# A change to a kernel

A Trainium2 kernel in Tile. Each change is traced through the code before it is run; then its result is given, and at the end why.

## The inputs

From the reference program:

~~~python
D_MODEL = 1024
BATCH = 1
SEQ = 2048
DEPTH = 1
DEC_BATCH = 1
DEC_SEQ = 64
PAST_LEN = 4096
CHUNK = 64
QBLK = 128
SB_HEADS = 8
SB_HEAD_DIM = 128
SB_WIDTH = SB_HEADS * SB_HEAD_DIM
POOL_WINDOWS = (2, 4, 8, 16)
POOL_GROUPS = len(POOL_WINDOWS)
POOL_WIDTH = D_MODEL
POOL_GROUP_DIM = POOL_WIDTH // POOL_GROUPS
POOL_BUF = max(POOL_WINDOWS) - 1
IN_COLS = 4 * SB_WIDTH + 2 * POOL_WIDTH + 2 * D_MODEL
EPS = 1e-6
kernel_name = "stickbreak_pool_gated_hybrid_step"
_drawn_inputs = setup_inputs
def setup_inputs(seed: int = 0) -> dict:
    key = jax.random.key(seed)
    ks = jax.random.split(key, 13)
    f = jnp.float32
    nrm = lambda k, s, sc: jax.random.normal(k, s, f) * sc
    return {
        "x_prompt": nrm(ks[0], (BATCH, SEQ, D_MODEL), 1.0),
        "x_sample": nrm(ks[1], (DEC_BATCH, DEC_SEQ, D_MODEL), 1.0),
        "cache_k": nrm(ks[2], (DEPTH, DEC_BATCH, PAST_LEN, SB_HEADS, SB_HEAD_DIM), 1.0),
        "cache_v": nrm(ks[3], (DEPTH, DEC_BATCH, PAST_LEN, SB_HEADS, SB_HEAD_DIM), 1.0),
        "state_pool": nrm(ks[4], (DEPTH, DEC_BATCH, POOL_BUF, POOL_WIDTH), 1.0),
        "norm_g": 1.0 + nrm(ks[5], (DEPTH, D_MODEL), 0.05),
        "w_in": nrm(ks[6], (DEPTH, D_MODEL, IN_COLS), D_MODEL ** -0.5),
        "w_pool": nrm(ks[7], (DEPTH, POOL_GROUPS, POOL_GROUP_DIM, POOL_GROUP_DIM), POOL_GROUP_DIM ** -0.5),
        "pool_scale": 1.0 + nrm(ks[8], (DEPTH, POOL_WIDTH), 0.1),
        "w_br_a": nrm(ks[9], (DEPTH, SB_WIDTH, D_MODEL), SB_WIDTH ** -0.5),
        "w_br_b": nrm(ks[10], (DEPTH, POOL_WIDTH, D_MODEL), POOL_WIDTH ** -0.5),
        "w_out": nrm(ks[11], (DEPTH, D_MODEL, D_MODEL), D_MODEL ** -0.5),
        "final_g": 1.0 + nrm(ks[12], (D_MODEL,), 0.05),
    }
def setup_inputs(seed=0):
    import zlib
    import numpy as np
    out = dict(_drawn_inputs(seed))
    spreads = {}
    factors = {'cache_k': 5.235}
    for name, (base, spread) in spreads.items():
        noise = np.random.default_rng([zlib.crc32(name.encode()), seed]).standard_normal(out[name].shape)
        drawn = base * np.exp(spread * noise) if base else spread * noise
        out[name] = __import__('jax').numpy.asarray(drawn.astype(out[name].dtype))
    for name, factor in factors.items():
        out[name] = (out[name] * factor).astype(out[name].dtype)
    return out
~~~

## The kernel

This version passes the check below. Parts that the changes do not touch are left out, as marked.

~~~python
from contextlib import ExitStack
import concourse.bass as bass
import concourse.tile as tile
from concourse import bass_utils, mybir
from concourse.masks import make_identity
from concourse._compat import with_exitstack
F32 = mybir.dt.float32
F32R = mybir.dt.float32r
AF = mybir.ActivationFunctionType
ALU = mybir.AluOpType
PSUM = bass.MemoryType.PSUM
DRAM = bass.MemoryType.DRAM
P = 128
D = 1024
KT = D // P
# ... lines 16 to 18 left out
DEC = 64
PAST = 4096
RA = SEQ // 2 + DEC
# ... lines 22 to 26 left out
SCALE = DH ** -0.5
NEG = -1e30
OFF_Q, OFF_K, OFF_V, OFF_GA, OFF_U, OFF_GB, OFF_M = (i * 1024 for i in range(7))
GROUPS_A = ((0, 512), (512, 256), (768, 320))
GROUPS_B = ((0, 512), (512, 512))
FINE_A = ((0, 256), (256, 256), (512, 256), (768, 320))
FINE_B = ((0, 256), (256, 256), (512, 256), (768, 256))
NR = 352
WFORMS = ("b11", "b21", "t2", "t1", "t3", "b22", "t4")
@with_exitstack
def kernel_body(
    ctx: ExitStack,
    tc: tile.TileContext,
    x_prompt, x_sample, cache_k, cache_v, state_pool, norm_g, w_in, w_pool,
    pool_scale, w_br_a, w_br_b, w_out, final_g,
# ... lines 42 to 47 stand in the diff
    kp, vp = k_prompt[0, 0], v_prompt[0, 0]
    ksm, vsm = k_sample[0, 0], v_sample[0, 0]
    win = w_in[0]
    dram = ctx.enter_context(tc.tile_pool(name="dram", bufs=1, space=DRAM))
    aT_d = dram.tile([D, R], F32, name="aT_d")
    bT_d = dram.tile([D, R], F32, name="bT_d")
    gb_d = dram.tile([D, R], F32, name="gb_d")
    sm_d = dram.tile([2 * D, R], F32, name="sm_d")
    mp_d = dram.tile([D, R], F32, name="mp_d")
    m_d = dram.tile([D, R], F32, name="m_d")
    tw_d = dram.tile([3, 4, D // 2, D // 2], F32, name="tw_d")
    const = ctx.enter_context(tc.tile_pool(name="const", bufs=1))
    ident = const.tile([P, P], F32, name="ident")
    make_identity(nc, ident)
    identr = const.tile([P, P], F32R, name="identr")
    rstd = const.tile([P, 17], F32, name="rstd")
    def split(hi, lo, src, eng=None):
        if eng == "v":
            nc.vector.tensor_copy(hi, src)
        else:
            nc.scalar.copy(hi, src)
        (nc.gpsimd if eng == "g" else nc.vector).tensor_tensor(lo, src, hi.bitcast(F32), op=ALU.subtract)
    def rsqrt_of_mean(out, ss, tmp):
        v = tmp[0]
        nc.vector.tensor_scalar(v, ss, 1.0 / D, EPS, op0=ALU.mult, op1=ALU.add)
        nc.scalar.activation(tmp[1], v, AF.Sqrt)
        nc.vector.reciprocal(out, tmp[1])
        nc.vector.tensor_tensor(tmp[1], out, out, op=ALU.mult)
        nc.vector.tensor_tensor(tmp[1], tmp[1], v, op=ALU.mult)
        nc.vector.tensor_scalar(tmp[1], tmp[1], -0.5, 1.5, op0=ALU.mult, op1=ALU.add)
        nc.vector.tensor_tensor(out, out, tmp[1], op=ALU.mult)
# ... lines 79 to 83 left out
    clock = [0.0]
    waiting = []
    def mm_ns(n):
        return max(107.0, n * 0.4167)
    def defer(delay, fn):
        waiting.append((clock[0] + delay, fn))
    def settle(final=False):
        for w in [w for w in waiting if final or w[0] <= clock[0]]:
            waiting.remove(w)
            clock[0] += w[1]() or 0.0
    def run(*gens):
        gens = [[g, t, 0.0] for g, t in gens if g is not None]
        while gens:
            g = min(gens, key=lambda x: x[2] / x[1])
            try:
                ns = next(g[0])
                g[2] += ns
                clock[0] += ns
            except StopIteration:
                gens.remove(g)
            settle()
    def chain(*gs):
        for g in gs:
            yield from g
    def take(gen, ns):
        t = 0.0
        while t < ns:
            try:
                d = next(gen)
            except StopIteration:
                return
            t += d
            yield d
    with ExitStack() as front:
        pool = front.enter_context(tc.tile_pool(name="front", bufs=1, side="left"))
        psum = front.enter_context(tc.tile_pool(name="fpsum", bufs=2, space=PSUM))
        sidex = ExitStack()
        side = sidex.enter_context(tc.tile_pool(name="side", bufs=1, side="right"))
        attx = ExitStack()
        attp = attx.enter_context(tc.tile_pool(name="attp", bufs=1, side="right"))
        def stage(name):
            return side.tile([P, 528], F32, name=name, tag="st", bufs=4)
        def outgoing(name):
            return pool.tile([P, 512], F32, name=name, tag="out", bufs=3)
        mask2 = side.tile([P, DEC], F32R, name="mask2")
        ident2 = side.tile([P, DEC], F32, name="ident2")
        pscale = side.tile([P, KT], F32, name="pscale")
        icnt = side.tile([P, 16], F32, name="icnt")
        hist = side.tile([P, KT, BUF], F32, name="hist")
        shist = side.tile([P, KT, BUF], F32, name="shist")
        ss = pool.tile([P, 17], F32, name="ss")
        sq = [pool.tile([P, 17], F32, name=f"sq{i}") for i in range(2)]
        nc.vector.memset(ss, 1.0)
        nc.scalar.activation(sq[0], ss, AF.Sqrt)
        hhi = pool.tile([P, KT, RA], F32R, name="hhi")
        hlo = pool.tile([P, KT, RA], F32R, name="hlo")
        def square_sum(c, b, m, xt):
            jk = attp.tile([P, 528], F32, name="jk", tag="be", bufs=8)
            acc = pool.tile([P, 1], F32, name="acc", tag="acc", bufs=4)
            nc.scalar.activation(jk[0:m, 0:512], xt[0:m, 0:512], AF.Square,
                                 accum_out=ss[0:m, c:c + 1] if b == 0 else acc[0:m])
            if b == 1:
                nc.vector.tensor_tensor(ss[0:m, c:c + 1], ss[0:m, c:c + 1], acc[0:m], op=ALU.add)
        def root(c0, n):
            rsqrt_of_mean(rstd[:, c0:c0 + n], ss[:, c0:c0 + n], [t[:, c0:c0 + n] for t in sq])
        def load_x(half, i, b, t):
# ... lines 150 to 205 stand in the diff
                    xt = stage("xs")
                    load_x(1, i, b, xt)
                    square_sum(9 + i, b, P, xt)
                yield 1.0
            root(9, 8)
        def build_h1(i0, i1):
            gain = norm_gain()
            for i in range(i0, i1):
                for b in range(2):
                    xt = attp.tile([P, 528], F32, name="xb", tag="be", bufs=8)
# ... lines 216 to 233 stand in the diff
                    for k in range(KT):
                        nc.tensor.matmul(ps[:, 0:n], whi[:, k], hhi[:, k, c0:c0 + n], start=k == 0, stop=False)
                        nc.tensor.matmul(ps[:, 0:n], whi[:, k], hlo[:, k, c0:c0 + n], start=False, stop=False)
                        nc.tensor.matmul(ps[:, 0:n], wlo[:, k], hhi[:, k, c0:c0 + n], start=False, stop=k == KT - 1)
                        if k == KT - 1:
                            evac(g, c0, n, ps)
                        if k % 2:
                            yield 6 * mm_ns(n)
        def groups_of(half):
            return GROUPS_A if half == 0 else GROUPS_B
        def slab_ns(half):
            return 24 * sum(mm_ns(n) for _, n in groups_of(half))
        def gate_evac(half, dst, row, silu):
            def evac(g, c0, n, ps):
                s = outgoing("sgm")
                nc.scalar.activation(s[:, 0:n], ps[:, 0:n], AF.Sigmoid)
                if silu:
                    nc.vector.tensor_tensor(s[:, 0:n], ps[:, 0:n], s[:, 0:n], op=ALU.mult)
                r0 = half * RA + c0
                nc.sync.dma_start(dst[row:row + P, r0:r0 + n], s[:, 0:n])
# ... lines 254 to 258 left out
        def pool_group(half, gi):
            w = WINDOWS[gi]
            groups = groups_of(half)
            parts, gates = {}, {}
            wraw = pool.tile([P, 2, 256], F32, name="wraw", tag="raw", bufs=3)
            nc.sync.dma_start(wraw, w_pool[0, gi].rearrange("(k p) c -> p k c", p=P))
            wphi = side.tile([P, 2, 256], F32R, name="wphi")
            wplo = side.tile([P, 2, 256], F32R, name="wplo")
            split(wphi, wplo, wraw)
            def pooled(hi, lo, t0, n, ext, start):
                cur, width = ext, 1
                while width < w:
                    nxt = side.tile([P, 528], F32, name=f"s{2 * width}")
                    c0 = BUF - w + 2 * width
                    nc.vector.tensor_tensor(nxt[:, c0:BUF + n], cur[:, c0:BUF + n],
                                            cur[:, c0 - width:BUF + n - width], op=ALU.add)
                    cur, width = nxt, width * 2
                b0 = w if start else 0
                if start:
                    nc.vector.tensor_tensor(cur[:, BUF:BUF + w], cur[:, BUF:BUF + w], icnt[:, 0:w], op=ALU.mult)
                    nc.vector.tensor_tensor(cur[:, BUF:BUF + w], cur[:, BUF:BUF + w], ext[:, BUF:BUF + w],
                                            op=ALU.subtract)
                res = cur[:, BUF + b0:BUF + n]
                nc.vector.scalar_tensor_tensor(res, res, 1.0 / w, ext[:, BUF + b0:BUF + n],
                                               op0=ALU.mult, op1=ALU.subtract)
                split(hi[:, t0:t0 + n], lo[:, t0:t0 + n], cur[:, BUF:BUF + n])
            def evac_u(s):
                c = gi * 2 + s
                def evac(g, c0, n, ps):
                    hi = side.tile([P, 512], F32R, name="phi", tag="qhi", bufs=3)
                    lo = side.tile([P, 512], F32R, name="plo", tag="qlo", bufs=3)
# ... lines 290 to 309 left out
                    if s == 1:
                        for t in range(2):
                            row, r0 = (gi * 2 + t) * P, half * RA + c0
# ... lines 313 to 317 left out
            def mapped(g, c0, n, s):
# ... lines 319 to 322 left out
                for k in range(2):
                    hi, lo = parts[k, g]
# ... lines 325 to 331 left out
                return 6 * mm_ns(n)
            yield from proj(groups, [(OFF_U + (gi * 2 + s) * P, evac_u(s)) for s in range(2)])
        def tail_out(c, src, dst):
            tr = psum.tile([P, 512], F32, name="tr")
            nc.tensor.transpose(tr[0:BUF, 0:P], src, ident)
            t = side.tile([P, P], F32, name="tl", tag="sgs", bufs=2)
            nc.scalar.copy(t[0:BUF], tr[0:BUF, 0:P])
            nc.sync.dma_start(dst[0, 0, :, c * P:(c + 1) * P], t[0:BUF])
            return 107.0
        def constants():
            nc.vector.tensor_copy(identr, ident)
            mtmp = side.tile([P, P], F32, name="mtmp", tag="sgs", bufs=2)
# ... lines 344 to 346 left out
            for src, dst in ((mtmp, mask2), (ident, ident2)):
                nc.vector.tensor_copy(dst[0:DEC], src[0:DEC, 0:DEC])
                nc.vector.tensor_copy(dst[DEC:P], src[DEC:P, DEC:P])
            for i in range(16):
                nc.gpsimd.memset(icnt[:, i:i + 1], 1.0 / (i + 1))
        def load_state():
            nc.sync.dma_start(pscale, pool_scale[0].rearrange("(c p) -> p c", p=P))
            sts = []
            for b in range(2):
                sts.append(stage("spool"))
                nc.sync.dma_start(sts[b][0:BUF, 0:512], state_pool[0, 0, :, b * 512:(b + 1) * 512])
            def turned():
                tr = psum.tile([P, 512], F32, name="tr")
                for c in range(KT):
                    nc.tensor.transpose(tr[:, c * 16:c * 16 + BUF], sts[c // 4][0:BUF, c % 4 * P:(c % 4 + 1) * P],
                                        ident[0:BUF, 0:BUF])
                nc.vector.tensor_copy(shist, tr[:, 0:P].rearrange("p (c b) -> p c b", c=KT)[:, :, 0:BUF])
# ... lines 364 to 371 left out
        def kchunk():
            return (attp.tile([P, 512], F32R, name="khi", tag="khi", bufs=4),
                    attp.tile([P, 512], F32R, name="klo", tag="klo", bufs=4))
        def vchunk():
            t = attp.tile([P, 2, 512], F32R, name="v", tag="v", bufs=4)
            return t[:, 0], t[:, 1]
        def natural(src, rows, dst):
            tr = psum.tile([P, 512], F32, name="tr")
            nt = (rows + P - 1) // P
            m = min(rows, P)
            for j in range(nt):
                nc.tensor.transpose(tr[0:m, j * P:(j + 1) * P], src[:, j * m:(j + 1) * m], ident)
            nat = outgoing("nat")
            nc.scalar.copy(nat[0:m, 0:nt * P], tr[0:m, 0:nt * P])
            for t in dst:
# ... lines 387 to 393 stand in the diff
            c0h = half * 2
            def staged(g, c0, n, ps):
                st = stage("kst")
                nc.scalar.copy(st[:, 0:n], ps[:, 0:n])
                return st, min(n, 1024 - c0), c0 // 512, c0 % 512
            def spill(kind, c, o, src):
                if half == 0:
                    if o == 0:
                        kvd[kind, hd, c] = dram.tile([P, 512], F32, name=f"{kind}d{hd}_{c}")
                    n = src.shape[-1]
                    nc.sync.dma_start(kvd[kind, hd, c][:, o:o + n], src)
            def evac_k(g, c0, n, ps):
                st, npr, c, o = staged(g, c0, n, ps)
                if o == 0:
                    out["k"][c0h + c] = kchunk()
                khi, klo = out["k"][c0h + c]
                split(khi[:, o:o + npr], klo[:, o:o + npr], st[:, 0:npr], "v")
                spill("k", c, o, st[:, 0:npr])
                if npr < n:
                    nc.sync.dma_start(sk_d[hd], st[:, npr:n])
                def rows():
                    r0 = half * 1024 + c0
                    natural(st[:, 0:npr], npr, [kp[r0:r0 + npr, hd, :]])
                    if npr < n:
                        natural(st[:, npr:n], DEC, [ksm[:, hd, :]])
                    return n * 0.85
                defer(6500 if fine else 2500, rows)
            def evac_v(g, c0, n, ps):
# ... lines 422 to 425 left out
                def rows():
                    r0 = half * 1024 + c0
                    nat = natural(st[:, 0:npr], npr, [vp[r0:r0 + npr, hd, :]])
                    split(vhi[:, o:o + npr], vlo[:, o:o + npr], nat[:, 0:npr], "v")
                    spill("v", c, o, nat[:, 0:npr])
                    if npr < n:
                        natural(st[:, npr:n], DEC, [vsm[:, hd, :], sv_d[hd]])
                    return n * 0.85
                defer(6500 if fine else 2500, rows)
            def evac_q(g, c0, n, ps):
                npr = min(n, 1024 - c0)
                blk, b0 = c0h + c0 // 512, c0 % 512
                if b0 == 0:
                    out["q"][blk] = (side.tile([P, 512], F32R, name="qhi", tag="qhi", bufs=3),
                                     side.tile([P, 512], F32R, name="qlo", tag="qlo", bufs=3))
                qhi, qlo = out["q"][blk]
                split(qhi[:, b0:b0 + npr], qlo[:, b0:b0 + npr], ps[:, 0:npr])
                if npr < n:
                    t = side.tile([P, P], F32, name="qsm", tag="sgs", bufs=2)
                    nc.scalar.copy(t[:, 0:DEC], ps[:, npr:n])
                    nc.sync.dma_start(sq_d[hd], t[:, 0:DEC])
            def evac_g(g, c0, n, ps):
                npr = min(n, 1024 - c0)
                blk, b0 = c0h + c0 // 512, c0 % 512
                if b0 == 0:
                    turn[0] += 1
                    out["g"][blk] = side.tile([P, 528], F32, name="sga", tag=f"s{2 << turn[0] % 4}")
                t = out["g"][blk][:, b0:b0 + npr]
                nc.scalar.activation(t, ps[:, 0:npr], AF.Sigmoid)
                nc.vector.tensor_tensor(t, ps[:, 0:npr], t, op=ALU.mult)
                if npr < n:
                    t = side.tile([P, P], F32, name="gsm", tag="sgs", bufs=2)
                    nc.scalar.activation(t[:, 0:DEC], ps[:, npr:n], AF.Sigmoid)
# ... lines 459 to 469 stand in the diff
            nc.gpsimd.affine_select(out=t, in_=t, compare_op=ALU.is_gt, fill=fill, base=0,
                                    pattern=[[-1, P]], channel_multiplier=1)
        def weights_of_block(z, off, carry, diag=False, be=None):
            if be is None:
                be = attp.tile([P, 528], F32, name="be", tag="be", bufs=8)
            om = attp.tile([P, 513], F32, name="om", tag="om", bufs=3)
            nc.scalar.activation(om[:, off:512], z[:, off:512], AF.Sigmoid, scale=-SCALE)
            nc.scalar.activation(be[:, off:512], z[:, off:512], AF.Sigmoid, scale=SCALE)
            if carry is None:
                nc.gpsimd.memset(om[:, 512:513], 1.0)
            else:
                nc.gpsimd.tensor_copy(om[:, 512:513], carry)
            if diag:
                strictly_causal(om[:, 384:512], 1.0)
                strictly_causal(be[:, 384:512], 0.0)
            rev = om[:, off:513][:, ::-1]
            nc.vector.tensor_tensor_scan(rev, rev, rev, 1.0, op0=ALU.mult, op1=ALU.bypass)
            nxt = attp.tile([P, 1], F32, name="carry", tag="carry", bufs=10)
            nc.gpsimd.tensor_copy(nxt, om[:, off:off + 1])
            nc.vector.tensor_tensor(be[:, off:512], be[:, off:512], om[:, off + 1:513], op=ALU.mult)
            return be, nxt
        def split_weights():
            t = attp.tile([P, 2, 512], F32R, name="a", tag="a", bufs=2)
            return t[:, 0], t[:, 1]
        class Stream:
            def __init__(self, half):
                self.half = half
                self.units = [(hd, qb, c, i) for hd in range(H) for qb in (2 * half + 1, 2 * half)
                              for c in range(qb, -1, -1) for i in range(4)]
                self.n = 0
                self.be = {}
                self.carry = {}
                self.split = {}
                self.att = {}
            def head_ns(self, hd):
                return sum(3 * mm_ns(P * (i + 1)) + (4 - i) * 109 + 3 * mm_ns(P * (4 - i)) if c == qb else 1732.0
                           for h_, qb, c, i in self.units if h_ == hd)
            def scores(self, n):
                hd, qb, c, i = self.units[n]
                out = heads[self.half, hd]
                diag = c == qb
                for cc in range(2 * self.half - 1, -1, -1):
                    if cc in out["k"]:
                        continue
                    for kind, chunk in (("k", kchunk), ("v", vchunk)):
                        raw = attp.tile([P, 512], F32, name=f"{kind}back", tag=f"{kind}raw", bufs=2)
                        nc.sync.dma_start(raw, kvd[kind, hd, cc])
                        out[kind][cc] = chunk()
                        split(*out[kind][cc], raw, "g")
                khi, klo = out["k"][c]
# ... lines 520 to 522 left out
                z = psum.tile([P, 512], F32, name="z")
# ... lines 524 to 530 left out
            def transposes(self, n):
                hd, qb, c, j = self.units[n]
                i0 = j if c == qb else 0
                tr = psum.tile([P, 512], F32, name="tr")
                for i in range(i0, 4):
                    be, off = self.be[hd, qb, c, i]
# ... lines 537 to 541 left out
            def products(self, n):
                hd, qb, c, j = self.units[n]
                vhi, vlo = heads[self.half, hd]["v"][c]
                ahi, alo = self.split.pop(n)
                first, last = c == qb and j == 0, c == 0 and j == 3
                if first:
                    self.acc = psum.tile([P, 512], F32, name="att")
# ... lines 549 to 571 left out
        def sample_stream():
# ... lines 573 to 576 left out
            def keys(n):
# ... lines 578 to 600 left out
                raws = []
                for e in range(2):
                    raw = attp.tile([P, 2, 2 * P], F32, name="kraw", bufs=2)
# ... lines 604 to 606 left out
                for hh in range(2):
                    tr = psum.tile([P, 512], F32, name="tr")
# ... lines 609 to 614 left out
            def scores(n):
# ... lines 616 to 622 left out
                be = attp.tile([P, 528], F32, name="be", tag="be", bufs=8)
                for hh in range(2):
                    khi, klo = ks[hh]
# ... lines 626 to 635 left out
                for e in range(1 if new else 2):
                    raw = attp.tile([P, 2, 2 * P], F32, name="vraw", bufs=2)
# ... lines 638 to 650 left out
            def transposes(n):
                hp, c = units[n]
                be, off, vs = st[n]
                m = DEC if c == NEW else P
                nt = (512 - off) // m
                tr = psum.tile([P, 512], F32, name="tr")
# ... lines 657 to 659 left out
                split(a[0:m, 0:nt, :, 0, :], a[0:m, 0:nt, :, 1, :],
                      tr[0:m, 0:nt * P].rearrange("p (j h q) -> p j h q", j=nt, h=2))
                st[n] = (a, vs, m, nt)
                return nt * 109.0
            def products(n):
                hp, c = units[n]
                a, vs, m, nt = st.pop(n)
                if c == NEW:
                    accs[0] = psum.tile([P, 512], F32, name="att")
# ... lines 669 to 675 left out
                if c == 0:
                    parts = []
                    for hh in range(2):
                        o = side.tile([P, P], F32, name="as", tag="sgs", bufs=2)
                        nc.scalar.copy(o, acc[:, hh * 256:hh * 256 + P])
                        nc.vector.tensor_tensor(o, acc[:, hh * 256 + P:(hh + 1) * 256], o, op=ALU.add)
                        parts.append(o)
                    def done():
                        tr = psum.tile([P, 512], F32, name="tr")
                        for hh in range(2):
                            nc.tensor.matmul(tr[:, hh * DEC:(hh + 1) * DEC], parts[hh], ident2, start=True, stop=True)
                        o2 = outgoing("as2")
                        nc.vector.tensor_tensor(o2[:, 0:P], tr[:, 0:P], gs[hp].rearrange("p h q -> p (h q)"),
                                                op=ALU.mult)
# ... lines 690 to 694 left out
                return nt * 2 * mm_ns(256)
            end = len(units)
            for n in range(-1, end + 2):
                if n + 1 < end:
                    yield from keys(n + 1)
                if 0 <= n < end:
                    yield scores(n)
                if 0 <= n - 1 < end:
                    yield transposes(n - 1)
                if 0 <= n - 2 < end:
                    yield products(n - 2)
        SAMPLE_NS = 32 * 3070.0 + 4 * 1500.0
        def heads_phase(half, first):
            att = Stream(half)
            pns = 4 * slab_ns(half)
            run((first, pns))
            for hd in range(H - 1):
                run((att.steps(hd), att.head_ns(hd)), (head_proj(half, hd + 1), pns),
                    (stats1(), 8.0) if half == 0 and hd == 2 else (None, 0))
                if half == 0 and hd == 2:
# ... lines 715 to 729 stand in the diff
        run((tail_att, tail_ns), (chain(*[proj(GROUPS_A, [branch_gate(0, c)]) for c in range(2)]), 2 * pns))
        rest = []
        for g in range(4):
            rest += [proj(GROUPS_A, [branch_gate(0, c)]) for c in (2 * g, 2 * g + 1) if c > 1]
            rest.append(proj(GROUPS_A, [merge_gate(0, 3 * g)]))
            rest.append(pool_group(0, g))
            rest += [proj(GROUPS_A, [merge_gate(0, 3 * g + i)]) for i in (1, 2)]
        rest += [proj(GROUPS_A, [merge_gate(0, c)]) for c in range(12, 2 * KT - 2)]
        run((sample_stream(), SAMPLE_NS), (chain(*rest), 28.0 * pns))
        fin = proj(GROUPS_A, [merge_gate(0, c) for c in (2 * KT - 2, 2 * KT - 1)])
        run((take(fin, 48 * mm_ns(512) - 1), 1.0))
        run((fin, 2 * 24 * (mm_ns(256) + mm_ns(320))), (build_h1(0, 4), 8 * 436.0))
        settle(True)
        first = head_proj(1, 0, True)
        run((take(first, 2 * fine_ns - 1), 2 * fine_ns), (build_h1(4, 8), 8 * 436.0))
        tail_att, tail_ns = heads_phase(1, first)
        pns = slab_ns(1)
        run((tail_att, tail_ns), (chain(*[proj(GROUPS_B, [branch_gate(1, c)]) for c in range(4)]), 4 * pns))
        rest = []
        for g in range(4):
            rest += [proj(GROUPS_B, [branch_gate(1, c)]) for c in (2 * g, 2 * g + 1) if c > 3]
            rest.append(pool_group(1, g))
        rest.append(proj(GROUPS_B, [merge_gate(1, 0)]))
        run((chain(*rest), 1.0))
# ... lines 754 to 756 left out
        wright = ctx.enter_context(tc.tile_pool(name="wright", bufs=1, side="right"))
        rform = ctx.enter_context(tc.tile_pool(name="rform", bufs=1, side="right"))
        wpool = {nm: wright for nm in WFORMS[:4]}
# ... lines 760 to 765 left out
        def weight_sums(i):
            for k in range(4):
                t = {}
                for nm, r, c in (("b11", 0, 0), ("b12", 0, 1), ("b22", 1, 1), ("b21", 1, 0)):
                    t[nm] = kept_tile("ws").rearrange("p a b -> p (a b)")[:, 0:512]
                    nc.gpsimd.dma_start(t[nm], weights[i][r * 512 + k * P:r * 512 + (k + 1) * P, c * 512:(c + 1) * 512])
                for j, out, x, y in differences(t):
                    nc.gpsimd.tensor_tensor(out, x, y, op=ALU.subtract)
                    nc.gpsimd.dma_start(tw_d[i, j, k * P:(k + 1) * P, :], out)
                yield 1.0
        def sums_step(i, k):
            t = {}
            for h in range(2):
                r = h * 512 + k * P
                raw = wright.tile([P, 2, 512], F32, name="wraw", bufs=2)
                nc.sync.dma_start(raw, weights[i][r:r + P, :].rearrange("p (j c) -> p j c", j=2))
                for j in range(2):
                    t[f"b{h + 1}{j + 1}"] = raw[:, j]
# ... lines 784 to 791 left out
        def form_half(i, nm, k, pin=False):
            if nm[0] == "t":
                src = tw_d[i, int(nm[1]) - 1]
            else:
                r, c = (int(x) - 1 for x in nm[1:])
                src = weights[i][r * 512:(r + 1) * 512, c * 512:(c + 1) * 512]
            raw = wright.tile([P, 2, 512], F32, name="wraw", bufs=2)
            pinned(nc.sync.dma_start(raw, src[k * P:(k + 2) * P].rearrange("(k p) c -> p k c", p=P)), pin)
            def halves():
                if k == 0:
                    wf[i, nm] = [wpool[nm].tile([P, 4, 512], F32R, name=f"{nm}{part}") for part in ("hi", "lo")]
                hi, lo = (t[:, k:k + 2] for t in wf[i, nm])
                pinned(nc.scalar.copy(hi, raw), pin)
                pinned(nc.vector.tensor_tensor(lo, raw, hi.bitcast(F32), op=ALU.subtract), pin)
            return halves
        def forms(i, nms, pin=False):
            todo = [(nm, k) for nm in nms for k in (0, 2)]
            ahead = [form_half(i, *h, pin) for h in todo[:2]]
            yield 1.0
            for n in range(len(todo)):
                ahead.pop(0)()
                if n + 2 < len(todo):
                    ahead.append(form_half(i, *todo[n + 2], pin))
                yield 1.0
        def row_form():
            return [rform.tile([P, 4, NR], F32R, name=nm, bufs=2) for nm in ("rhi", "rlo")]
        wf, rf = {}, {}
        def before_closing():
            yield from weight_sums(0)
            yield from weight_sums(1)
            for p in range(2):
                hi, lo = rf[p] = row_form()
                for k in (0, 2):
                    raw = wright.tile([P, 2, 512], F32, name="wraw", bufs=2)
                    src = aT_d[p * 512 + k * P:p * 512 + (k + 2) * P, 0:NR].rearrange("(k p) r -> p k r", p=P)
                    nc.sync.dma_start(raw[:, :, 0:NR], src)
                    split(hi[:, k:k + 2], lo[:, k:k + 2], raw[:, :, 0:NR])
                    yield 1.0
            yield from forms(0, ("b11", "b21", "t1", "t2"), True)
        run((chain(*[proj(GROUPS_B, [merge_gate(1, c)]) for c in range(1, 2 * KT)]), 15 * slab_ns(1)),
            (before_closing(), 21.0))
        settle(True)
    wleft = ctx.enter_context(tc.tile_pool(name="wleft", bufs=1, side="left"))
    wpool.update((nm, wleft) for nm in WFORMS[4:])
    def product(ps, stat, mov, first, cols, rows):
        for k in range(4):
            nc.tensor.matmul(ps, stat[0][:, k, cols], mov[0][:, k, rows], start=first and k == 0, stop=False,
                             skip_group_check=True)
            nc.tensor.matmul(ps, stat[0][:, k, cols], mov[1][:, k, rows], start=False, stop=False,
# ... lines 841 to 847 stand in the diff
        t = kept_tile(name)
        if len(ps.shape) == 2:
            t = t.rearrange("p a b -> p (a b)")[0:ps.shape[0], 0:ps.shape[1]]
        nc.scalar.copy(t, ps)
        return t
    pairs = [(half * RA + i * P, half * 1024 + i * P) for half in range(2) for i in range(0, 8, 2)]
    merged, of, s12, s34 = {}, {}, {}, {}
    def fetch(n, halves=(0, 1)):
        r0 = pairs[n][0]
        for h in halves:
            t = pool.tile([P, 4, 256], F32, name=("mt", "mb")[h], bufs=1 + h)
            merged.setdefault(n, {})[h] = t
            nc.sync.dma_start(t, m_d[h * 512:(h + 1) * 512, r0:r0 + 256].rearrange("(k p) r -> p k r", p=P))
    def residual(src, m):
        xt = pool.tile([P, D], F32, name="xo", bufs=4)
        nc.sync.dma_start(xt[0:m], src)
        return xt
# ... lines 865 to 870 left out
    def group(n, names, srcs):
        hi, lo = (t.rearrange("p a b -> p (a b)")[:, 0:len(names) * 512].rearrange("p (j k c) -> p j k c", k=4, c=P)
                  for t in row_form())
        for j, (nm, src) in enumerate(zip(names, srcs)):
            split(hi[:, j], lo[:, j], src)
            of[n, nm] = (hi[:, j], lo[:, j])
# ... lines 877 to 884 left out
    def out_sums(n, spare):
        r11, r12, r21, r22 = blocks(n)
        s12[n] = sum_tile("s1"), spare("s2")
        nc.vector.tensor_tensor(s12[n][0], r21, r22, op=ALU.add)
        nc.vector.tensor_tensor(s12[n][1], s12[n][0], r11, op=ALU.subtract)
    def out_his(n):
        t = [x.rearrange("p a b -> p (a b)")[:, 0:1024].rearrange("p (j k c) -> p j k c", k=4, c=P) for x in row_form()]
        for j, (nm, src) in enumerate(zip(("s2", "s1"), s12[n][::-1])):
            nc.scalar.copy(t[0][:, j], src)
            of[n, nm] = (t[0][:, j], t[1][:, j])
    def out_los(n):
        r11, r12, r21, r22 = blocks(n)
        s1, s2 = s12.pop(n)
        for nm, src in (("s2", s2), ("s1", s1)):
            nc.vector.tensor_tensor(of[n, nm][1], src, of[n, nm][0].bitcast(F32), op=ALU.subtract)
        s34[n] = [kept_block(nm) for nm in ("s3", "s4")]
        nc.vector.tensor_tensor(s34[n][0], r11, r21, op=ALU.subtract)
# ... lines 902 to 912 left out
    with tc.manual_schedule(engines={E.PE, E.DVE, E.Activation, E.SP}):
        gates = ctx.enter_context(tc.tile_pool(name="gates", bufs=1, side="left"))
        rowx = ExitStack()
        rowp = rowx.enter_context(tc.tile_pool(name="rowp", bufs=1, side="left"))
# ... lines 917 to 919 left out
        raws, sgs_, mps, x1, x2, x5, xs_, ys_ = {}, {}, {}, {}, {}, {}, {}, {}
        def load_rows(s, nm):
            i, t, _ = order[s]
            src = (aT_d, bT_d)[i]
            a, b = int(nm[1]) - 1, int(nm[2]) - 1
            raws[nm] = rowp.tile([P, 4, NR], F32, name=nm)
            r0 = (2 * t + a) * NR
            nc.sync.dma_start(raws[nm], src[b * 512:(b + 1) * 512, r0:r0 + NR].rearrange("(k p) r -> p k r", p=P))
        def sum3():
            raws["s3"] = rowp.tile([P, 4, NR], F32, name="s3")
# ... lines 930 to 954 left out
        def emit(src, other, hold=False):
# ... lines 956 to 959 left out
            if other is not None:
                nc.vector.tensor_tensor(other, src, other, op=ALU.add)
                src = other
# ... lines 963 to 973 left out
        for i, base, nms, at in ((0, 2, WFORMS[4:], [5, 6, 7, 8, 9, 10]),
                                 (1, 28, WFORMS, [30 + (8 * h) // 5 for h in range(14)]),
                                 (2, 70, WFORMS, [71 + h for h in range(10)] + [85, 86, 87, 88])):
# ... lines 977 to 991 left out
        for nm in ("r21", "r11", "r22"):
# ... lines 993 to 1054 left out
        g_bc = []
        done = []
        def norm_sums(i):
            xt, m, _ = done[i]
# ... lines 1059 to 1066 left out
        def norm_scale(n=2, m=P):
# ... lines 1068 to 1073 left out
            for i in range(n):
                xt, m, dst = done[i]
                for b in range(2):
                    bs = slice(b * 512, (b + 1) * 512)
# ... lines 1078 to 1089 left out
        def add_late():
            while late:
                xt, bs, other = late.pop(0)
# ... lines 1093 to 1096 left out
        for n, (_, r) in enumerate(pairs):
# ... lines 1098 to 1119 left out
            else:
                tail = [pool.tile([P, 4, 256], F32, name=nm, bufs=b) for nm, b in (("mt", 1), ("mb", 2))]
                for h in range(2):
                    src = m_d[h * 512:(h + 1) * 512, 1024:RA].rearrange("(k p) r -> p k r", p=P)
# ... lines 1124 to 1143 left out
            if last:
                both = row_form()
# ... lines 1146 to 1165 left out
        xt = xts[0]
        norm_sums(1)
        norm_root()
        for b, terms in enumerate((((0, "b11"), (1, "b21")), ((0, "b11"), (0, "t1"), (1, "b22")))):
            ps = accumulator("x")
            left_to_do = 4 * len(terms)
            for h, nm in terms:
                for k in range(4):
                    first = left_to_do == 4 * len(terms)
# ... lines 1175 to 1178 left out
            bs = slice(b * 512, (b + 1) * 512)
# ... lines 1180 to 1193 left out
def kernel(**inputs):
# ... lines 1195 to 1201 left out
    for name in _INS:
        a = _np.ascontiguousarray(inputs[name])
        arrays[f"in_{name}_dram"] = a
        args.append(nc.dram_tensor(f"in_{name}_dram", a.shape, _mybir.dt.from_np(a.dtype), kind="ExternalInput").ap())
    for i, (shape, dtype) in enumerate(_OUTS):
        dt = _mybir.dt.from_np(_np.dtype(dtype))
        args.append(nc.dram_tensor(f"out_{i}_dram", shape, dt, kind="ExternalOutput").ap())
    with _tile.TileContext(nc) as tc:
        with tc.manual_schedule(engines={_mybir.EngineType.PE}):
# ... lines 1211 to 1213 left out
~~~

## The check

Each version is built for the chip and then run in the instruction-level simulator with its race detector on. The run must end, and the outputs must be finite and agree with the reference within bounds. A version can fail by a data race, a semaphore race, a deadlock, NaN or inf, wrong values, a read of memory that it has not written, or a refusal by the build. The simulator fills memory that was never written with NaN and refuses most reads of bytes that still belong to an earlier tile. Tile gives a tile its slot at its first write; tiles of one tag take their slots in the order in which the code first writes them, while other ready work may be reordered; a deadlock over slots is found when the kernel is built.

## Change 1, to the kernel above

~~~diff
--- before.py
+++ after.py
@@ -42,6 +42,7 @@
     y_prompt, y_sample, k_prompt, v_prompt, pool_prompt, k_sample, v_sample, pool_sample,
 ):
     nc = tc.nc
+    E = mybir.EngineType
     xp, xs = x_prompt[0], x_sample[0]
     yp, ys = y_prompt[0], y_sample[0]
     ck, cv = cache_k[0, 0], cache_v[0, 0]
@@ -150,56 +151,57 @@
             src, m = row_tile(half, i)
             nc.sync.dma_start(t[0:m, 0:512], src[:, b * 512:(b + 1) * 512])
             return m
-        def norm_gain():
+        def gain_row():
+            ones = side.tile([P, P], F32, name="ones", tag="sgs", bufs=2)
+            nc.gpsimd.memset(ones[0:1], 1.0)
+            row = attp.tile([P, 2, 512], F32, name="g_row", tag="v", bufs=4)
+            nc.sync.dma_start(row[0:1], norm_g[0:1].rearrange("o (b c) -> o b c", b=2))
+            return ones, row
+        def norm_gain(row=None):
+            ones, row = row or gain_row()
             g = []
             for b in range(2):
-                g.append(attp.tile([P, 528], F32, name="g_bc", tag="be", bufs=8))
-                nc.sync.dma_start(g[b][:, 0:512], norm_g[0:1, b * 512:(b + 1) * 512].broadcast_to([P, 512]))
+                g.append(psum.tile([P, 512], F32, name="att"))
+                nc.tensor.matmul(g[b], ones[0:1], row[0:1, b], start=True, stop=True)
             return g
         def normalise(half, i, b, m, xt, gain):
             c = half * 9 + i
             x = xt[0:m, 0:512]
-            if b and c > 1:
-                nc.vector.tensor_scalar(x, x, rstd[0:m, c:c + 1], None, op0=ALU.mult)
-                nc.gpsimd.tensor_tensor(x, x, gain[b][0:m, 0:512], op=ALU.mult)
-            else:
-                nc.vector.scalar_tensor_tensor(x, x, rstd[0:m, c:c + 1], gain[b][0:m, 0:512],
-                                               op0=ALU.mult, op1=ALU.mult)
-        def transposed_h(i, b, m, xt):
-            tr = psum.tile([P, 512], F32, name="tr")
+            nc.vector.scalar_tensor_tensor(x, x, rstd[0:m, c:c + 1], gain[b][0:m, 0:512],
+                                           op0=ALU.mult, op1=ALU.mult)
+        def turned_h(m, xt, name="tr"):
+            tr = psum.tile([P, 512], F32, name=name)
             trv = tr.rearrange("p (j r) -> p j r", j=4)
             for j in range(4):
                 nc.tensor.transpose(trv[:, j, 0:m], xt[0:m, j * P:(j + 1) * P], ident[0:m, 0:m])
-            split(hhi[:, b * 4:b * 4 + 4, i * P:i * P + m], hlo[:, b * 4:b * 4 + 4, i * P:i * P + m],
-                  trv[:, :, 0:m])
+            return trv[:, :, 0:m]
+        def block_h(t, i, b, m):
+            return t[:, b * 4:b * 4 + 4, i * P:i * P + m]
+        def transposed_h(i, b, m, xt):
+            split(block_h(hhi, i, b, m), block_h(hlo, i, b, m), turned_h(m, xt))
             return 436.0
         x0 = {}
         gain0 = []
-        def prepare_x0(i0, i1):
-            for i in range(i0, i1):
-                m = DEC if i == 8 else P
-                if 4 <= i < 8:
-                    both = attp.tile([P, 2, 512], F32, name="xt2", tag="v", bufs=4)
-                for b in range(2):
-                    if i < 4:
-                        xt = attp.tile([P, 512], F32, name="xt", tag=("khi", "klo")[b], bufs=4)
-                    elif i < 8:
-                        xt = both[:, b]
-                    else:
-                        xt = stage("xt")
-                    load_x(0, i, b, xt)
-                    square_sum(i, b, m, xt)
-                    x0[i, b] = xt
-            if not gain0:
-                gain0.extend(norm_gain())
-            root(i0, i1 - i0)
-            for i in range(i0, i1):
-                for b in range(2):
-                    normalise(0, i, b, DEC if i == 8 else P, x0[i, b], gain0)
-        def build_h0(i0, i1):
-            for i in range(i0, i1):
-                for b in range(2):
-                    yield transposed_h(i, b, DEC if i == 8 else P, x0[i, b])
+        def rows0(i):
+            return DEC if i == 8 else P
+        def fetch_x0(i, bs=(0, 1)):
+            for b in bs:
+                if i < 4:
+                    xt = attp.tile([P, 512], F32, name="xt", tag=("khi", "klo")[b], bufs=4)
+                elif i < 6:
+                    xt = attp.tile([P, 512], F32, name="xt", tag=("kraw", "vraw")[b], bufs=2)
+                else:
+                    if b == 0:
+                        x0[i] = attp.tile([P, 2, 512], F32, name="xt2", tag="v", bufs=4)
+                    xt = x0[i][:, b]
+                load_x(0, i, b, xt)
+                x0[i, b] = xt
+        def squares_x0(i):
+            for b in range(2):
+                square_sum(i, b, rows0(i), x0[i, b])
+        def normalise_x0(i):
+            for b in range(2):
+                normalise(0, i, b, rows0(i), x0[i, b], gain0)
         def stats1():
             for i in range(8):
                 for b in range(2):
@@ -216,18 +218,24 @@
                     load_x(1, i, b, xt)
                     normalise(1, i, b, P, xt, gain)
                     yield transposed_h(i, b, P, xt)
-        def load_w(src, kts, width, eng=None):
-            whi = pool.tile([P, kts, width], F32R, name="whi", tag="whi", bufs=2)
-            wlo = pool.tile([P, kts, width], F32R, name="wlo", tag="wlo", bufs=2)
-            sv = src.rearrange("(k p) c -> p k c", p=P)
-            step = 512 // width
-            for k in range(0, kts, step):
-                raw = pool.tile([P, step, width], F32, name="raw", tag="raw", bufs=3)
-                nc.sync.dma_start(raw, sv[:, k:k + step, :])
-                split(whi[:, k:k + step], wlo[:, k:k + step], raw, eng)
+        def raw_w(col, k, spare=False):
+            if spare:
+                raw = attp.tile([P, 513], F32, name="raws", tag="om", bufs=3)[:, 0:512].rearrange("p (k c) -> p k c", k=4)
+            else:
+                raw = pool.tile([P, 4, P], F32, name="raw", tag="raw", bufs=3)
+            nc.sync.dma_start(raw, win[:, col:col + P].rearrange("(k p) c -> p k c", p=P)[:, k:k + 4, :])
+            return raw
+        def form_w(spare=False):
+            if spare:
+                return [attp.tile([P, KT, P], F32R, name=nm, tag="a", bufs=2) for nm in ("wqhi", "wqlo")]
+            return [pool.tile([P, KT, P], F32R, name=nm, tag=nm, bufs=2) for nm in ("whi", "wlo")]
+        def load_w(col, eng=None, spare=False):
+            whi, wlo = form_w(spare)
+            for k in range(0, KT, 4):
+                split(whi[:, k:k + 4], wlo[:, k:k + 4], raw_w(col, k), eng)
             return whi, wlo
-        def proj(groups, slabs, eng=None):
-            ws = [load_w(win[:, col:col + P], KT, P, eng) for col, _ in slabs]
+        def proj(groups, slabs, eng=None, ws=()):
+            ws = list(ws) + [load_w(col, eng, n == 2) for n, (col, _) in enumerate(slabs) if n >= len(ws)]
             for g, (c0, n) in enumerate(groups):
                 for (whi, wlo), (_, evac) in zip(ws, slabs):
                     ps = psum.tile([P, 512], F32, name="pj")
@@ -387,7 +395,7 @@
                 nc.sync.dma_start(t.rearrange("(j p) d -> p j d", p=m),
                                     nat[0:m, 0:nt * P].rearrange("p (j d) -> p j d", d=P))
             return nat
-        def head_proj(half, hd, fine=False):
+        def head_proj(half, hd, fine=False, ws=()):
             groups = groups_of(half)
             col = hd * P
             out = {"k": {}, "v": {}, "q": {}, "g": {}}
@@ -459,11 +467,12 @@
                     nc.vector.tensor_tensor(t[:, 0:DEC], ps[:, npr:n], t[:, 0:DEC], op=ALU.mult)
                     nc.sync.dma_start(sg_d[hd], t[:, 0:DEC])
             if fine:
-                yield from proj(FINE_B if half else FINE_A, [(OFF_K + col, evac_k), (OFF_V + col, evac_v)], "g")
+                yield from proj(FINE_B if half else FINE_A,
+                                [(OFF_K + col, evac_k), (OFF_V + col, evac_v), (OFF_Q + col, evac_q)], "g", ws)
             else:
                 yield from proj(groups, [(OFF_K + col, evac_k)])
                 yield from proj(groups, [(OFF_V + col, evac_v)])
-            yield from proj(groups, [(OFF_Q + col, evac_q)])
+                yield from proj(groups, [(OFF_Q + col, evac_q)])
             yield from proj(groups, [(OFF_GA + col, evac_g)])
             heads[half, hd] = out
         def strictly_causal(t, fill):
@@ -715,15 +724,82 @@
                     load_state()
             settle(True)
             return chain(att.steps(H - 1), att.steps(None)), att.head_ns(H - 1) + 6000.0
-        fine_ns = 2 * 24 * mm_ns(256)
-        first = head_proj(0, 0, True)
-        prepare_x0(0, 2)
-        run((build_h0(0, 2), 1.0))
-        run((take(first, 1.0), 1.0))
-        for i0, i1 in ((2, 4), (4, 6), (6, 9)):
-            prepare_x0(i0, i1)
-        for i0, i1 in ((2, 4), (4, 6), (6, 9)):
-            run((take(first, fine_ns - 1000), fine_ns), (build_h0(i0, i1), 4 * 436.0))
+        fine_ns = 3 * 24 * mm_ns(256)
+        with tc.manual_schedule(engines={E.Activation, E.DVE, E.SP}):
+            ws = [form_w(), form_w(), form_w(True)]
+            raws = {}
+            def raw0(n, k):
+                raws[n, k] = raw_w((OFF_K, OFF_V, OFF_Q)[n], k, 2 * n + k // 4 > 2)
+            def split0(n, k):
+                split(*(t[:, k:k + 4] for t in ws[n]), raws.pop((n, k)), "g")
+            fetch_x0(0, (0,))
+            row = gain_row()
+            fetch_x0(0, (1,))
+            fetch_x0(1)
+            for n, k in ((0, 0), (0, 4), (1, 0)):
+                raw0(n, k)
+            for i in (2, 3):
+                fetch_x0(i)
+            for n, k in ((1, 4), (2, 0), (2, 4)):
+                raw0(n, k)
+            for i in range(4, 9):
+                fetch_x0(i)
+            gain0.extend(norm_gain(row))
+            def turns(i, name="tr"):
+                return [turned_h(rows0(i), x0[i, b], name) for b in range(2)]
+            def hi(i, b, tr):
+                nc.scalar.copy(block_h(hhi, i, b, rows0(i)), tr)
+            def lo(i, b, tr):
+                nc.vector.tensor_tensor(block_h(hlo, i, b, rows0(i)), tr, block_h(hhi, i, b, rows0(i)).bitcast(F32),
+                                        op=ALU.subtract)
+            def turn_x0(i, name="tr"):
+                for b, tr in enumerate(turns(i, name)):
+                    hi(i, b, tr)
+                    lo(i, b, tr)
+                clock[0] += 872.0
+            for i in range(2):
+                squares_x0(i)
+                root(i, 1)
+                if i == 0:
+                    normalise_x0(0)
+            normalise_x0(1)
+            tr = [turns(0)]
+            for b in range(2):
+                hi(0, b, tr[0][b])
+            for k in (0, 4):
+                split0(0, k)
+            tr.append(turns(1, "z"))
+            for b in range(2):
+                hi(1, b, tr[1][b])
+            for b in range(2):
+                for i in range(2):
+                    lo(i, b, tr[i][b])
+            for k in (0, 4):
+                split0(1, k)
+            first = head_proj(0, 0, True, ws)
+            def go(n):
+                run((take(first, n * 6 * mm_ns(256) - 1.0), 1.0))
+            for g, tiles in enumerate(((2, 3), (4, 5), (6, 7, 8))):
+                squares_x0(tiles[0])
+                go(3)
+                root(tiles[0], 1)
+                go(1)
+                if g == 0:
+                    for k in (0, 4):
+                        split0(2, k)
+                normalise_x0(tiles[0])
+                for i in tiles[1:]:
+                    squares_x0(i)
+                root(tiles[1], len(tiles) - 1)
+                go(4)
+                for i in tiles[1:]:
+                    normalise_x0(i)
+                go(2)
+                turn_x0(tiles[0])
+                go(2)
+                for i in tiles[1:]:
+                    turn_x0(i)
+            run((take(first, 72 * mm_ns(320) - 1.0), 1.0))
         constants()
         tail_att, tail_ns = heads_phase(0, first)
         pns = slab_ns(0)
@@ -841,7 +917,6 @@
                              skip_group_check=True)
             nc.tensor.matmul(ps, stat[1][:, k, cols], mov[0][:, k, rows], start=False, stop=k == 3,
                              skip_group_check=True)
-    E = mybir.EngineType
     bpsum = ctx.enter_context(tc.tile_pool(name="bpsum", bufs=2, space=PSUM))
     ahead = {}
     def kept(ps, name):
~~~

### Trace

1. The hunks, in order.
   - `E` moves to the top of the body.
   - `norm_gain` now builds the gain with a K=1 matmul into two PSUM tiles `att`, from `ones` (tag `sgs`) and `row` (tag `v`). `normalise` uses one DVE instruction for every case. `transposed_h` is divided, and `fetch_x0`, `squares_x0` and `normalise_x0` replace `prepare_x0`. Tags `khi`, `klo`, `kraw`, `vraw`, `v` are used.
   - `load_w` becomes `raw_w`/`form_w`, with spares in `om` and `a`.
   - `head_proj` in fine mode takes Q as a third slab.
   - The start is one hand-ordered block for ACT, DVE and SP. The late `E =` line goes.

2. Is the gain matmul legal and fully written? `nc.tensor.matmul(g[b], ones[0:1], row[0:1, b], start=True, stop=True)` has [1,128] stationary, [1,512] moving and [128,512] out, 2048 bytes, one bank. `memset(ones[0:1], 1.0)` writes the one row read, and the DMA fills `row[0:1]` as [1,2,512]. Both are F32. Every output is 1.0 times a gain. The bits are cleared by `start=True` on a private bank, so nothing stale is added.

3. Is `gain` legal as a DVE operand? `scalar_tensor_tensor(x, x, rstd..., gain[b]...)` has x in SBUF, a pointer scalar in SBUF and one tensor from PSUM. The Trainium skill's PSUM page allows at most one PSUM tensor input on VectorE and excludes pointer scalars. The former GpSimd multiply, which could not read PSUM, is removed with the change. This closes.

4. PSUM slots. The printed tags of `fpsum` are `tr`, `pj`, `z`, `att`, two banks each, eight in all. `gain0` holds both `att` banks until `normalise_x0(8)`. The next `att` writers are `Stream.products`, reached through `heads_phase(0, first)`, later in code. `turns(1, "z")` takes both `z` banks, released by `lo(1, b, ...)`, before any `scores`.

5. SP order against `raw` slots. `raw0` (0,0),(0,4),(1,0) give 2n+k//4 = 0, 1, 2, so three `raw` buffers of three. (1,4),(2,0),(2,4) give 3, 4, 5, so three `om` buffers of three. No load waits for a split. The spare view is 512 of 513 columns as [P,4,128], which matches `ws[n][:, k:k+4]`.

6. x slots. Tiles 0 to 3 fill four `khi` and four `klo`; 4 and 5 fill two `kraw` and two `vraw` (2048 bytes, the size of [P,2,256]). `row` and tiles 6, 7, 8 fill the four `v`. All loads go out without a reuse.
   Now the reuse: `kchunk()` in `evac_k` of group 0 takes the slot of tile 0, last read by `turns(0)` earlier in code. The chunk for c0=512 takes tile 1's slot, also turned. `wqhi` and `wqlo` take the two `a` slots, 4096 bytes each, the same as [P,2,512].

7. Could the second V chunk want a `v` slot while tiles 6 to 8 hold three and chunk 0 the fourth? Each fine group has 3 slabs of 4 yields, 12 steps, of 6*107 = 642 ns where it is 256 wide. The loop runs 3+1+4+2+2 = 12 steps, so pass g runs group g. `evac_v` of group 2 falls at step 8 in pass 2; its split is inside `rows`, deferred by 6500 from the clock after step 7. Steps 8, 9, 10 add 1926, then `turn_x0(6)` adds 872, giving 2798; other deferred rows add only `n * 0.85`, about 218 each. Tile 6 has had its last read well before 6500. The allocating line of `evac_v` is left out, but a slot is taken only at first write. The first chunk takes `row`'s slot, last read by the gain matmul. No cycle here.

8. Are the hidden activations written before the slabs read them? Group 0 reads columns 0:256, tiles 0 and 1, which `hi` and `lo` write before `go`. Pass 0 ends with tiles 2 and 3 (256:512) for group 1; pass 1 with 4 and 5 (512:768); pass 2 with 6, 7, 8 (768:1088) for the 320-wide group. Tile 8 has m=64, columns 1024:1088, inside `RA` = 1088.
   Weights: K by `split0(0, ...)`, V by `split0(1, ...)` before the first step. Q by `split0(2, ...)` after step 4, while Q is first read at step 9.

9. Statistics. `root(i, 1)` for 0 and 1, then `root(2,1)`, `root(3,1)`, `root(4,1)`, `root(5,1)`, `root(6,1)`, `root(7,2)`: nine columns, each after its squares and before its `normalise_x0`. Rows 64 up of column 8 are 1.0 from the memset.

10. Other slots in program order. `turn_x0` writes two `tr` tiles and evacuates both before another `tr` is wanted; `natural` evacuates its own. `st` has 4: K and V of one group live about 10 steps, so at most three are live. `turns(0)` keeps both `tr` until `lo`, and no `tr` is requested between, since tile 1 uses `z`. The dependencies point backward in code for ACT, DVE and SP.

11. Is V complete before the stream reads it? Group 3's `evac_v` is at its step 8. What follows is at least four Q steps of 800 ns and the GA slab, 24*(213+107+133), about 10900 ns; together over 14000, above 6500. For half 1 the GA slab alone is about 10240. The rows fire inside `run((first, pns))`.

12. Half 1. `take(first, 2 * fine_ns - 1)` with fine_ns = 72*107 = 7704 covers 24 steps, groups 0 and 1 of `FINE_B`, columns 0:512, which `build_h1(0, 4)` wrote. The third slab takes the two `a` slots, whose stream and sample users precede it in code, and gives them back before the next stream. `evac_q` takes two of three `qhi`; the pool tiles were finished by `settle(True)`.

13. `ones` for `build_h1(0, 4)` takes `sgs`, two slots. Sample's `parts` hold both until the deferred `done`. If `done` came after the gain matmul on PE there would be a cycle. The delay is left out. Between the end of the sample stream and `build_h1` stands `take(fin, 48 * mm_ns(512) - 1)`, over 10000 ns of clock with `settle()` each step, while the printed delays are 2500 and 6500. That order holds unless the unseen delay is unusually long. `att` is free too, as `parts` has already copied `acc`.

14. Names. `raws`, `row`, `tr`, `hi`, `lo`, `ws` become body names. `raws` is bound again later, after `raw0` and `split0` have been used for the last time; the printed nested functions bind their own `hi`, `lo`, `tr`. `E` is bound before its first use. No new tag appears and no borrowed tile is larger than its tag's slot, so space does not grow. Unseen callers of the old `load_w` signature cannot be examined.

15. Nothing printed leads to a fault. The riskiest accesses are the second V chunk's reuse of a `v` slot, closed by `turn_x0(tiles[0])` coming before the 6500 ns deferral, and `ones` on `sgs`, covered by the `take(fin, ...)` run. The forecast is a pass; the remaining risk is a slot cycle through a left-out line.

Verdict before the run: it passes the check (chance of passing: 82 in 100).

### Result

The version passed the check.

## Why change 1 passed

A near version deadlocked:

~~~text
DeadlockException: Deadlock detected!
Tile kback_14695 (needed by I-14696, InstDMACopy from kernel.py::527) is waiting for a slot of tag 'kraw' of pool 'attp' (bufs=2); all of that tag's slots are held by kback_13714, kback_13725.
Tile vback_14701 (needed by I-14702, InstDMACopy from kernel.py::527) is waiting for a slot of tag 'vraw' of pool 'attp' (bufs=2); all of that tag's slots are held by vback_13720, vback_13731.
Tile g_row_13171 (needed by I-13172, InstDMACopy from kernel.py::158) is waiting for a slot of tag 'a' of pool 'attp' (bufs=2); all of that tag's slots are held by wqhi_13152, wqlo_13153.
[cut]
~~~

From that version to this one:

~~~diff
--- before.py
+++ after.py
@@ -155,5 +155,5 @@
             ones = side.tile([P, P], F32, name="ones", tag="sgs", bufs=2)
             nc.gpsimd.memset(ones[0:1], 1.0)
-            row = attp.tile([P, 2, 512], F32, name="g_row", tag="a", bufs=2)
+            row = attp.tile([P, 2, 512], F32, name="g_row", tag="v", bufs=4)
             nc.sync.dma_start(row[0:1], norm_g[0:1].rearrange("o (b c) -> o b c", b=2))
             return ones, row
@@ -191,10 +191,8 @@
                 elif i < 6:
                     xt = attp.tile([P, 512], F32, name="xt", tag=("kraw", "vraw")[b], bufs=2)
-                elif i < 8:
+                else:
                     if b == 0:
                         x0[i] = attp.tile([P, 2, 512], F32, name="xt2", tag="v", bufs=4)
                     xt = x0[i][:, b]
-                else:
-                    xt = stage("xt")
                 load_x(0, i, b, xt)
                 x0[i, b] = xt
~~~

The easiest place to break is half 1. `first = head_proj(1, 0, True)` now carries Q as a third slab, so `load_w(..., n == 2)` puts `wqhi` and `wqlo` in both slots of tag `a`. They stay there until Q's last fine group. `run` draws from `first` before `build_h1(4, 8)`, whose `norm_gain()` then writes a fresh `g_row`. Q's groups at columns 512 to 1023 need the `hhi` and `hlo` which that same `build_h1` makes with this gain.

The near version had `g_row` in tag `a`. Its message says g_row_13171 waits while wqhi_13152 and wqlo_13153 hold all slots. The code order places this `g_row` in `build_h1(4, 8)` and the pair in `head_proj(1, 0, True)`: the start block's row is written before its `wqhi` and `wqlo`, and that of `build_h1(0, 4)` comes before half 1's pair. The waiting `kback` and `vback` are likely downstream.

Here `tag="v", bufs=4` breaks the cycle. Half 0's V readers precede it, half 1's first V chunk is written only by `rows` deferred 6500, and the row is free after two matmuls. In the start block `row` and tiles 6, 7, 8 fill exactly four `v` slots, and the later V chunks follow their last readers. The rule, from the check and the message: a tile gets its slot at its first write, and when all of that tag's slots are held, the holders must not all need the waiter.

On a chip. No chip run of this version is shown, and a pass in the simulator leaves that open.

The trace in hindsight. The forecast was right. Steps 6 and 7 decided the start block: four `v` tiles in four slots, chunk 0 after the gain matmul, and the second V chunk deferred past the turning of tile 6. Step 12 saw `wqhi` and `wqlo` take both `a` slots in half 1 but did not ask where the second `g_row` of `build_h1(4, 8)` gets its slot; that is the place the near version broke. Step 13 examined `ones` only for `build_h1(0, 4)`. The pass settles the doubt over `done` in step 13, whose delay is left out, the allocating line of `evac_v` in step 7, and the unseen callers in step 14.

To carry over. When a weight slab is parked in a borrowed tag across several groups and holds all of that tag's slots, list every tile of that tag first written while it is held, in each half, and check that none feeds the activations which the slab's remaining matmuls need.
